# A change to a kernel

A Trainium2 kernel in Tile. Each change is traced through the code before it is run; then its result is given, and at the end why.

## The inputs

From the reference program:

~~~python
D_MODEL = 1024
BATCH = 1
SEQ = 1024
DEPTH = 1
HGRN_EXPAND = 128
HGRN_WIDTH = D_MODEL
HGRN_HEADS = HGRN_WIDTH // HGRN_EXPAND
HGRN_HEAD_V = HGRN_WIDTH // HGRN_HEADS
HGRN_CHUNK = 16
POOL_WINDOWS = (2, 4, 8, 16)
POOL_GROUPS = len(POOL_WINDOWS)
POOL_WIDTH = D_MODEL
POOL_GROUP_DIM = POOL_WIDTH // POOL_GROUPS
D_FF = 4 * D_MODEL
IN_COLS = 4 * HGRN_WIDTH + POOL_WIDTH + 2 * D_MODEL
DEEPNORM_ALPHA = (2.0 * DEPTH) ** 0.25
DEEPNORM_BETA = (8.0 * DEPTH) ** -0.25
LN_EPS = 1e-5
RMS_EPS = 1e-6
kernel_name = "hgrn2_multiscale_pool_gated_hybrid_deepnorm"
_drawn_inputs = setup_inputs
def setup_inputs(seed: int = 0) -> dict:
    key = jax.random.key(seed)
    ks = jax.random.split(key, 15)
    f32 = jnp.float32
    nrm = lambda k, s: jax.random.normal(k, s, f32)
    return {
        "x": nrm(ks[0], (BATCH, SEQ, D_MODEL)),
        "w_in": nrm(ks[1], (DEPTH, D_MODEL, IN_COLS)) * D_MODEL ** -0.5,
        "lb_logits": nrm(ks[2], (DEPTH + 1, HGRN_WIDTH)) * 0.5,
        "hgrn_norm_g": 1.0 + 0.05 * nrm(ks[3], (DEPTH, HGRN_WIDTH)),
        "w_a": nrm(ks[4], (DEPTH, HGRN_WIDTH, D_MODEL)) * HGRN_WIDTH ** -0.5,
        "w_pool": nrm(ks[5], (DEPTH, POOL_GROUPS, POOL_GROUP_DIM, POOL_GROUP_DIM)) * POOL_GROUP_DIM ** -0.5,
        "pool_scale": 1.0 + 0.05 * nrm(ks[6], (DEPTH, POOL_WIDTH)),
        "w_out": nrm(ks[7], (DEPTH, D_MODEL, D_MODEL)) * (D_MODEL ** -0.5) * DEEPNORM_BETA,
        "ln1_g": 1.0 + 0.05 * nrm(ks[8], (DEPTH, D_MODEL)),
        "ln1_b": 0.02 * nrm(ks[9], (DEPTH, D_MODEL)),
        "w_up": nrm(ks[10], (DEPTH, D_MODEL, D_FF)) * D_MODEL ** -0.5,
        "w_down": nrm(ks[11], (DEPTH, D_FF, D_MODEL)) * (D_FF ** -0.5) * DEEPNORM_BETA,
        "ln2_g": 1.0 + 0.05 * nrm(ks[12], (DEPTH, D_MODEL)),
        "ln2_b": 0.02 * nrm(ks[13], (DEPTH, D_MODEL)),
    }
def setup_inputs(seed=0):
    import zlib
    import numpy as np
    out = dict(_drawn_inputs(seed))
    spreads = {}
    factors = {'lb_logits': 6.24, 'hgrn_norm_g': 8.0, 'pool_scale': 4.593, 'ln1_b': 2.727, 'ln2_b': 2.755}
    for name, (base, spread) in spreads.items():
        noise = np.random.default_rng([zlib.crc32(name.encode()), seed]).standard_normal(out[name].shape)
        drawn = base * np.exp(spread * noise) if base else spread * noise
        out[name] = __import__('jax').numpy.asarray(drawn.astype(out[name].dtype))
    for name, factor in factors.items():
        out[name] = (out[name] * factor).astype(out[name].dtype)
    return out
~~~

## The kernel

This version passes the check below. Parts that the changes do not touch are left out, as marked.

~~~python
import math
from contextlib import ExitStack, nullcontext
import concourse.bass as bass
import concourse.tile as tile
from concourse import mybir
from concourse.masks import make_identity
from concourse._compat import with_exitstack
F32 = mybir.dt.float32
F32R = mybir.dt.float32r
U32 = mybir.dt.uint32
AF = mybir.ActivationFunctionType
ALU = mybir.AluOpType
_TC = dict(schedule_with_timeline_sim=True)
P = 128
S = 1024
D = 1024
FF = 4096
KT = D // P
HEADS = 8
HALF = 512
CH = HALF // P
SUB = 16
NB = HALF // SUB
HALO = 16
LINE = 16
WINDOWS = (2, 4, 8, 16)
ALPHA = 2.0 ** 0.25
LN_EPS = 1e-5
RMS_EPS = 1e-6
QSCALE = float(P) ** -0.5
PSUM = bass.MemoryType.PSUM
@with_exitstack
def tile_hybrid_block(
    ctx: ExitStack,
    tc: tile.TileContext,
    x: bass.AP,
# ... lines 37 to 45 left out
    w_up: bass.AP,
    w_down: bass.AP,
    ln2_g: bass.AP,
    ln2_b: bass.AP,
    out: bass.AP,
):
    nc = tc.nc
    V, A, G, PE = nc.vector, nc.scalar, nc.gpsimd, nc.tensor
    x2, out2 = x[0], out[0]
    w_in, w_a, w_out, w_up, w_down, w_pool = (
        t[0] for t in (w_in, w_a, w_out, w_up, w_down, w_pool)
    )
    const = ctx.enter_context(tc.tile_pool(name="const", bufs=1))
    pp = ctx.enter_context(tc.tile_pool(name="pp", bufs=4, space=PSUM))
    hd = ctx.enter_context(tc.tile_pool(name="hd", bufs=1, space=bass.MemoryType.DRAM))
    stat = ctx.enter_context(tc.tile_pool(name="stat", bufs=1))
    pad = ctx.enter_context(tc.tile_pool(name="pad", bufs=1, side="right"))
    G.memset(pad.tile([P, 24], F32, name="pad_top"), 0.0)
    act_scope, rows_scope, w_scope = ExitStack(), ExitStack(), ExitStack()
    act = act_scope.enter_context(tc.tile_pool(name="act", bufs=42))
    rows = rows_scope.enter_context(tc.tile_pool(name="rows", bufs=8, side="right"))
    wp = w_scope.enter_context(tc.tile_pool(name="wp", bufs=3, side="right"))
    seq = [0]
    def nm(s):
        seq[0] += 1
        return f"{s}_{seq[0]}"
    def act_tile():
        return act.tile([P, HALF], F32R, tag="act", name=nm("act"))
    def ps_tile(tag="pj", bufs=4):
        return pp.tile([P, HALF], F32, tag=tag, name=nm("ps_" + tag), bufs=bufs)
    def f(t):
        return t.bitcast(F32)
    def load_weight(src, shape, pool=None, tag="", bufs=3, urgent=True):
        n = shape[0] * shape[1]
        pool = pool or wp
        with tc.high_priority() if urgent else nullcontext():
            raw = wp.tile([P, 1024], F32, tag="raw", name=nm("raw"), bufs=2)
            hi = pool.tile([P, 1024], F32R, tag=tag + "wh", name=nm("wh"), bufs=bufs)
            lo = pool.tile([P, 1024], F32R, tag=tag + "wl", name=nm("wl"), bufs=bufs)
            nc.sync.dma_start(out=raw[:, :n].rearrange("p (a b) -> p a b", b=shape[1]), in_=src)
            A.copy(hi[:, :n], raw[:, :n])
            V.tensor_sub(lo[:, :n], raw[:, :n], f(hi[:, :n]))
        return tuple(t[:, :n].rearrange("p (a b) -> p a b", b=shape[1]) for t in (hi, lo))
    def load_cols(src, c0, kt=KT, ncols=P, **kw):
        return load_weight(src[:, c0 : c0 + ncols].rearrange("(k p) c -> p k c", p=P), (kt, ncols), **kw)
    def load_rows(src, r0, **kw):
        return load_weight(src[r0 : r0 + P, :].rearrange("p (k c) -> p k c", c=HALF), (2, HALF), **kw)
    def mm3(ps, terms):
        n = len(terms)
        for i, (wh, wl, xh, xl) in enumerate(terms):
            PE.matmul(ps, wh, xh, start=i == 0, stop=False)
            PE.matmul(ps, wh, xl, start=False, stop=False)
            PE.matmul(ps, wl, xh, start=False, stop=i == n - 1)
    def split_act(src):
        hi, lo = act_tile(), act_tile()
        A.copy(hi, src)
        V.tensor_sub(lo, src, f(hi))
        return hi, lo
    ident = const.tile([P, P], F32, name="ident")
    make_identity(nc, ident)
    cmask = const.tile([P, P], F32, name="cmask")
# ... lines 107 to 111 left out
    eps_rms = const.tile([P, 1], F32, name="eps_rms")
    G.memset(eps_rms, RMS_EPS)
    eps_ln = const.tile([P, 1], F32, name="eps_ln")
    G.memset(eps_ln, LN_EPS)
    inv_n = const.tile([P, HALO], F32, name="inv_n")
    for i in range(HALO):
        G.memset(inv_n[:, i : i + 1], 1.0 / (i + 1))
    xh = [[None] * KT for _ in range(2)]
    xl = [[None] * KT for _ in range(2)]
    def split_x(u, rt, th, tl, step=CH, banks=False):
        for k in range(KT):
            th[u][k], tl[u][k] = act_tile(), act_tile()
        for c0 in range(0, CH, step):
            w = slice(c0 * P, (c0 + step) * P)
            for k in range(KT):
                ps = ps_tile("hg" if k % 2 and banks else "tr", 2)
                for c in range(c0, c0 + step):
                    PE.transpose(ps[:, c * P : (c + 1) * P], rt[c][:, k * P : (k + 1) * P], ident)
                A.copy(th[u][k][:, w], ps[:, w])
                V.tensor_sub(tl[u][k][:, w], ps[:, w], f(th[u][k][:, w]))
    rt = []
    for t in range(8):
        rt.append(rows.tile([P, D], F32, tag="rows", name=nm("xr")))
        nc.sync.dma_start(out=rt[t], in_=x2[t * P : (t + 1) * P, :])
        if t == 0:
            early = {D: load_cols(w_in, D, urgent=False)}
    split_x(0, rt[:CH], xh, xl, 2, True)
    early[0] = load_cols(w_in, 0, urgent=False)
    split_x(1, rt[CH:], xh, xl, CH, True)
    prm_r = f(act_tile())[0:32, 0:P]
    nc.sync.dma_start(out=prm_r[0:16, :], in_=lb_logits.rearrange("l (j p) -> (l j) p", p=P))
    nc.sync.dma_start(out=prm_r[16:24, :], in_=hgrn_norm_g[0].rearrange("(j p) -> j p", p=P))
    nc.sync.dma_start(out=prm_r[24:32, :], in_=pool_scale[0].rearrange("(j p) -> j p", p=P))
    prm = const.tile([P, 32], F32, name="prm")
    ps = ps_tile("tr", 2)
    PE.transpose(ps[:, 0:32], prm_r, ident[0:32, 0:32])
    V.tensor_copy(prm, ps[:, 0:32])
    g_col, pscale = prm[:, 16:24], prm[:, 24:32]
    lb = const.tile([P, 8], F32, name="lb")
    one_lb = const.tile([P, 8], F32, name="one_lb")
    e01 = const.tile([P, 16], F32, name="e01")
# ... lines 153 to 160 left out
    with tc.tile_pool(name="tmp", bufs=1, side="right") as tmp:
        starts = tmp.tile([P, NB, SUB], F32, name="starts")
        G.memset(starts, 0.0)
        G.memset(starts[:, :, 0:1], 1.0)
        att = [tmp.tile([P, CH, P], F32, name=f"att{i}") for i in range(2)]
        for t in att:
            G.memset(t, 0.0)
        def tt(tag, bufs=1):
            return tmp.tile([P, HALF], F32, tag=tag, name=nm(tag), bufs=bufs)
        def tw(tag, bufs=1):
            width = HALF + (HALO if tag == "sig" else 2 * HALO)
            return tmp.tile([P, width], F32, tag=tag, name=nm(tag), bufs=bufs)[:, : HALO + HALF]
        def small(tag, shape, bufs=2):
            n = math.prod(shape[1:])
            t = tmp.tile([P, max(n, LINE)], F32, tag=tag, name=nm(tag), bufs=bufs)[:, :n]
            return t if len(shape) == 2 else t.rearrange("p (a b) -> p a b", b=shape[2])
        def project(c0, evac):
            wh, wl = early[c0] if c0 in early else load_cols(w_in, c0)
            for u in range(2):
                ps = ps_tile()
                n = HALF // 2 if c0 == D and u == 0 else HALF
                for w in (slice(i, i + n) for i in range(0, HALF, n)):
                    mm3(ps[:, w], [(wh[:, k], wl[:, k], xh[u][k][:, w], xl[u][k][:, w]) for k in range(KT)])
                with tc.high_priority():
                    evac(u, ps)
        def head_inputs(h):
            fs, qs, og = [], [], []
            def ev_f(u, ps):
                t = tw("sig", 4)[:, :HALF]
                A.activation(t, ps, AF.Sigmoid)
                V.tensor_scalar(t, t, one_lb[:, h : h + 1], lb[:, h : h + 1], ALU.mult, ALU.add)
                fs.append(t)
            def ev_q(u, ps):
                t = tt("q", 3)
                A.activation(t, ps, AF.Sigmoid)
                V.scalar_tensor_tensor(t, ps, QSCALE, t, ALU.mult, ALU.mult)
                qs.append(t)
            def ev_og(u, ps):
                t = tt("og", 3)
                A.activation(t, ps, AF.Sigmoid)
                og.append(t)
            project(1 * D + h * P, ev_f)
            project(0 * D + h * P, ev_q)
            project(3 * D + h * P, ev_og)
            return fs, qs, og
        def pair_values(h):
            ws = [
                load_weight(
                    w_in[k4 * P : (k4 + 4) * P, 2 * D + h * P : 2 * D + (h + 2) * P].rearrange("(k p) c -> p k c", p=P),
# ... lines 210 to 214 left out
            for u in range(2):
                v = tmp.tile([P, CH, 2, P], F32, tag="v", name=nm("v"), bufs=3)
# ... lines 217 to 227 left out
        def blk(t):
            return t.rearrange("p (b s) -> p b s", s=SUB)
        def pair(t):
            return t.rearrange("p (b e s) -> p b e s", e=2, s=SUB)
        def half64(t, e):
            return t.rearrange("p (c e b s) -> p c e b s", e=2, b=2, s=2 * SUB)[:, :, e]
        def bc(a, shape):
            return a.unsqueeze(len(a.shape)).to_broadcast(shape)
        def hgrn(h, u, ft, q, v, og, state):
# ... lines 237 to 242 left out
            T = small("T", [P, NB])
# ... lines 244 to 277 left out
            q64 = tmp.tile([P, CH, 2, 32], F32, tag="q64", name=nm("q64"))
            k64 = tmp.tile([P, CH, 2, 32], F32, tag="k64", name=nm("k64"))
# ... lines 280 to 288 left out
            pt = ps_tile("tr", 2)
# ... lines 290 to 293 left out
            ds = ps_tile("hg", 2)
# ... lines 295 to 304 left out
            sc = ps_tile("hg", 2)
# ... lines 306 to 327 left out
            o = ps_tile("hg", 2)
# ... lines 329 to 345 left out
            pt = ps_tile("tr", 2)
# ... lines 347 to 351 left out
        def apply_w_a(hp, parts):
            ws = [load_rows(w_a, (hp + i) * P) for i in range(2)]
            for j in range(8):
                if m[j] is None:
                    m[j] = rows.tile([P, S], F32, tag="rows", name=nm("m"))
# ... lines 357 to 370 left out
        parts = {}
# ... lines 372 to 388 left out
                def ev_pv(u, ps):
                    t = tw("sig", 4)
                    if u == 0:
                        G.memset(t[:, 0:HALO], 0.0)
                    else:
                        G.tensor_copy(t[:, 0:HALO], pv[i][0][:, HALF:])
                    A.copy(t[:, HALO:], ps)
                    pv[i][u] = t
# ... lines 397 to 401 left out
        for g, win in enumerate(WINDOWS):
# ... lines 403 to 405 left out
            for u in range(2):
                for i in range(2):
                    cur = pv[i][u]
                    for lev in range(g + 1):
                        s = 1 << lev
                        nx = tw("tA" if lev % 2 == 0 else "tC")
                        lo = 2 * s - 1
                        V.tensor_add(nx[:, lo:], cur[:, lo:], cur[:, lo - s : HALO + HALF - s])
                        cur = nx
                    pd = tt("tD")
# ... lines 416 to 419 left out
                    hl = tmp.tile([P, 2, HALF], F32R, tag="v", name=nm("pl"), bufs=3)
                    hi, lo = hl[:, 0], hl[:, 1]
                    A.copy(hi, pd)
                    V.tensor_sub(lo, pd, f(hi))
                    pl[u][i] = (hi, lo)
            wph, wpl = load_cols(w_pool[g], 0, kt=2, ncols=256)
            for i in range(2):
                j = 2 * g + i
                gb = [None, None]
                def ev_gb(u, ps):
                    gb[u] = tt("og", 3)
                    A.activation(gb[u], ps, AF.Sigmoid)
                def ev_ga(u, ps):
                    t = tt("tE")
                    A.activation(t, ps, AF.Sigmoid)
                    mu = m[j][:, u * HALF : (u + 1) * HALF]
                    V.tensor_mul(mu, mu, t)
                project(6 * D + j * P, ev_gb)
                project(5 * D + j * P, ev_ga)
                for u in range(2):
                    ps = ps_tile()
                    mm3(ps, [
                        (wph[:, c, i * P : (i + 1) * P], wpl[:, c, i * P : (i + 1) * P], *pl[u][c])
                        for c in range(2)
                    ])
                    V.scalar_tensor_tensor(gb[u], ps, pscale[:, j : j + 1], gb[u], ALU.mult, ALU.mult)
                    mu = m[j][:, u * HALF : (u + 1) * HALF]
                    V.tensor_add(mu, mu, gb[u])
                    merged[u][j] = split_act(mu)
    def stats(t, cc, st):
        V.bn_stats(st[:, cc], t[:, cc * HALF : (cc + 1) * HALF])
    def layer_norm(t, st, gamma, beta, fast=0):
        mv = stat.tile([P, 4], F32, tag="lmv", name=nm("lmv"), bufs=4)
        mean, rstd = mv[:, 0:1], mv[:, 2:3]
        V.bn_aggr(mv[:, 0:2], st)
        A.activation(rstd, mv[:, 1:2], AF.Sqrt, bias=eps_ln)
        if fast:
            parts = [slice(i, i + D // fast) for i in range(0, D, D // fast)]
            for w in parts:
                V.scalar_tensor_tensor(t[:, w], t[:, w], mean, gamma[:, w], ALU.subtract, ALU.mult)
            V.reciprocal(rstd, rstd)
            for w in parts:
                V.scalar_tensor_tensor(t[:, w], t[:, w], rstd, beta[:, w], ALU.mult, ALU.add)
            return
        V.reciprocal(rstd, rstd)
        V.tensor_scalar(mv[:, 3:4], mean, rstd, -1.0, ALU.mult, ALU.mult)
        A.activation(t, t, AF.Identity, bias=mv[:, 3:4], scale=rstd)
        V.tensor_mul(t, t, gamma)
        G.tensor_add(t, t, beta)
    def stat_tile():
        return stat.tile([P, 2, 6], F32, tag="lst", name=nm("lst"), bufs=8)
    def ln_params(pool, **srcs):
        out = []
        for name, src in srcs.items():
            out.append(pool.tile([P, D], F32, tag="ln_" + name, name="ln_" + name))
            nc.scalar.dma_start(out=out[-1], in_=src.to_broadcast([P, D]))
        return out
    NP = FF // P // 2
    hid = [[hd.tile([P, HALF], F32, tag=f"h{i}_{s}", name=f"h{i}_{s}") for s in range(7)] for i in range(NP)]
    xd = [hd.tile([P, D], F32, tag=f"x{t}", name=f"x{t}") for t in range(8)]
    r = [None] * 8
    xc = {name: [None] * CH for name in ("a11", "a12", "a22", "s1", "s2", "s3", "s4")}
    xf = {name: [None] * CH for name in ("a11", "a12")}
    def split(src, tile_of):
        hi, lo = tile_of(), tile_of()
        A.copy(hi, src)
        V.tensor_sub(lo, src, f(hi))
        return hi, lo
    def transposed(u, k):
        ps = ps_tile("tr", 2)
        for c in range(CH):
            PE.transpose(ps[:, c * P : (c + 1) * P], r[u * CH + c][:, k * P : (k + 1) * P], ident)
        return ps
    def first_tokens():
        for k in range(KT):
            name, kp = ("a11", "a12")[k // CH], k % CH
            ps = transposed(0, k)
            xc[name][kp] = split(ps, act_tile)
            xf[name][kp] = f(act_tile())
            A.copy(xf[name][kp], ps)
    def second_tokens():
        s1 = []
        for kp in range(CH):
            ps = transposed(1, kp)
            a21 = f(act_tile())
            A.copy(a21, ps)
            ps = transposed(1, kp + CH)
            xc["a22"][kp] = split(ps, xx_tile)
            s1.append(f(act_tile()))
            V.tensor_add(s1[kp], a21, ps)
            V.tensor_sub(a21, xf["a11"][kp], a21)
            xc["s3"][kp] = split(a21, xx_tile)
            s2 = xf["a11"][kp]
            V.tensor_sub(s2, s1[kp], s2)
            xc["s2"][kp] = split(s2, act_tile)
            V.tensor_sub(xf["a12"][kp], xf["a12"][kp], s2)
        for kp in range(CH):
            xc["s1"][kp] = split(s1[kp], act_tile)
        for kp in range(CH):
            xc["s4"][kp] = split(xf["a12"][kp], act_tile)
    xx = act_scope.enter_context(tc.tile_pool(name="xx", bufs=1, reuse_waits="tile"))
    n_x = [0]
    def xx_tile():
        n_x[0] += 1
        return act_tile() if n_x[0] > 15 else xx.tile([P, HALF], F32R, tag="x", name=nm("x"), bufs=15)
    with tc.tile_pool(name="wo", bufs=1, side="right", reuse_waits="tile") as mp:
        moving = dict(pool=mp, tag="m", bufs=2)
        st1 = [None] * 8
        for cc in range(2):
            wo = []
            for k2 in range(0, KT, 2):
                hi, lo = load_weight(
                    w_out[k2 * P : (k2 + 2) * P, cc * HALF : (cc + 1) * HALF].rearrange("(k p) c -> p k c", p=P),
                    (2, HALF), **({} if (cc * 8 + k2) // 2 in (0, 1, 2, 5, 6, 7) else moving),
                )
                for k in range(2):
                    wo.append((hi[:, k], lo[:, k]))
            if cc == 0:
                g1, b1 = ln_params(mp, g1=ln1_g, b1=ln1_b)
            for t in range(8):
                u, c = divmod(t, CH)
                if cc == 0:
                    r[t] = rows.tile([P, D], F32, tag="rows", name=nm("r"))
                    st1[t] = stat_tile()
                    nc.sync.dma_start(out=r[t], in_=x2[t * P : (t + 1) * P, :])
                ps = ps_tile()
                w = slice(c * P, (c + 1) * P)
                mm3(ps, [(merged[u][k][0][:, w], merged[u][k][1][:, w], *wo[k]) for k in range(KT)])
                rc = r[t][:, cc * HALF : (cc + 1) * HALF]
                V.scalar_tensor_tensor(rc, rc, ALPHA, ps, ALU.mult, ALU.add)
                stats(r[t], cc, st1[t])
                if cc == 1:
                    layer_norm(r[t], st1[t], g1, b1, 2 if c >= CH - 2 else 0)
                    nc.sync.dma_start(out=xd[t], in_=r[t])
                    if t == CH - 1:
                        first_tokens()
        second_tokens()
    w_scope.close()
    rows_scope.close()
    first_w = ctx.enter_context(tc.tile_pool(name="fw", bufs=1, side="right", reuse_waits="tile"))
    def down_rows(pool, b, g):
        raw = pool.tile([P, 4, D], F32, tag="draw", name=nm("draw"), bufs=2)
        r0 = (b * M + g * 2) * 2 * P
        for k in range(0, 4, 2):
            nc.sync.dma_start(
                out=raw[:, k : k + 2], in_=w_down[r0 + k * P : r0 + (k + 2) * P, :].rearrange("(k p) c -> p k c", p=P)
            )
        v = raw.rearrange("p (g s) (n c) -> p g s n c", s=2, n=2)
        return [v[:, :, s, n] for s in range(2) for n in range(2)]
    M = 4
    with tc.tile_pool(name="up", bufs=1, side="right", reuse_waits="tile") as up:
        def c_tile():
            return up.tile([P, HALF], F32, tag="c", name=nm("c"), bufs=8)
        def w_raw(i):
            raw = []
            for kh in range(2):
                t = up.tile([P, CH, 2, P], F32, tag="raw", name=nm("raw"), bufs=2)
                nc.sync.dma_start(
                    out=t.rearrange("p k n c -> p k (n c)"),
                    in_=w_up[kh * HALF : (kh + 1) * HALF, i * 2 * P : (i + 1) * 2 * P].rearrange("(k p) c -> p k c", p=P),
                )
                raw += [t[:, :, 0], t[:, :, 1]]
            return raw
        def w_part(src):
            return split(src, lambda: up.tile([P, CH, P], F32R, tag="w", name=nm("w"), bufs=14))
        def w_diff(a, b):
            t = up.tile([P, CH, P], F32, tag="t", name=nm("t"), bufs=3)
            V.tensor_sub(t, a, b)
            return t
        def prod(ps, w, name, first):
            wh, wl = w
            for k, (th, tl) in enumerate(xc[name]):
                PE.matmul(ps, wh[:, k], th, start=first and k == 0, stop=False, skip_group_check=True)
                PE.matmul(ps, wh[:, k], tl, start=False, stop=False, skip_group_check=True)
                PE.matmul(ps, wl[:, k], th, start=False, stop=k == CH - 1, skip_group_check=True)
        def copied(ps):
            t = c_tile()
            A.copy(t, ps)
            return t
        def added(a, ps):
            V.tensor_add(a, a, ps)
            return a
        def relu2(t, src):
            A.activation(t, src, AF.Relu)
            A.activation(t, t, AF.Square)
            return t
        for i in range(NP):
            b11, b12, b21, b22 = w_raw(i)
            pa, pc, pz = ps_tile(), ps_tile(), ps_tile("hg", 2)
            with tc.high_priority() if i < 2 else nullcontext():
                w1, w2 = w_part(b11), w_part(b21)
            prod(pa, w1, "a11", True)
            c11 = copied(pa)
            prod(pc, w2, "a12", True)
            if i == NP - 2:
                ws0 = [down_rows(first_w, 0, g) for g in range(2)]
            t1 = w_diff(b12, b11)
            t2 = w_diff(b22, t1)
            prod(pa, w_part(t2), "s2", False)
            h11 = relu2(added(c11, pc), c11)
            c21 = copied(pa)
            prod(pz, w_part(w_diff(b22, b12)), "s3", True)
            c22 = copied(pz)
            prod(pa, w_part(t1), "s1", False)
            V.tensor_sub(t2, b21, t2)
            prod(pz, w_part(t2), "a22", False)
            h22 = relu2(added(c22, pa), c22)
            prod(pa, w_part(b22), "s4", False)
            h21 = relu2(added(c21, pz), c21)
            h12 = relu2(c_tile(), pa)
            def put(slot, t):
                nc.sync.dma_start(out=hid[i][slot], in_=t)
            s1 = c_tile()
            V.tensor_add(s1, h21, h22)
            put(4, s1)
            put(3, h22)
            V.tensor_sub(h21, h11, h21)
            put(5, h21)
            put(0, h11)
            s2 = c_tile()
            V.tensor_sub(s2, s1, h11)
            put(2, s2)
            s4 = c_tile()
            V.tensor_sub(s4, h12, s2)
            put(1, h12)
            put(6, s4)
    act_scope.close()
    with (
        tc.tile_pool(name="dn", bufs=1, reuse_waits="tile") as dn,
        tc.tile_pool(name="dr", bufs=1, side="right", reuse_waits="tile") as dr,
    ):
        def d_tile(tag, bufs, dt=F32):
            return (dn if tag == "dt" else dr).tile([P, 2, HALF], dt, tag=tag, name=nm(tag), bufs=bufs)
        def d_split(src, tag):
            return split(src, lambda: d_tile(tag, 8, F32R))
        def d_diff(a, b):
            t = d_tile("dt", 5)
            V.tensor_sub(t, a, b)
            return t
        touched = set()
        def add_to(t, n, ps):
            y = r[t][:, n * HALF : (n + 1) * HALF]
            if (t, n) not in touched:
                V.scalar_tensor_tensor(y, y, ALPHA, ps, ALU.mult, ALU.add)
                touched.add((t, n))
            else:
                V.tensor_add(y, y, ps)
        steps = (
            ("p1", 0, 1, True, (0, 0)), ("p6", 2, 1, False, (1, 0)), ("p7", 5, 0, True, (1, 1)),
            ("p4", 3, 0, False, (1, 0)), ("p5", 4, 1, False, (1, 1)), ("p2", 1, 0, True, (0, 0)),
            ("p3", 6, 1, False, (0, 1)),
        )
        NBLK = NP // M
        for b in range(NBLK):
            banks = [
                [ps_tile() for _ in range(CH)],
                [ps_tile(tag, 2) for tag in ("hg", "hg", "tr", "tr")],
            ]
            if b % 2:
                banks.reverse()
            ws = [down_rows(dn if b % 2 else first_w, b, g) for g in range(2)] if b else ws0
            if b == 0:
                for t in range(8):
                    r[t] = dn.tile([P, D], F32, tag="y", name=nm("y"), bufs=8)
                    nc.gpsimd.dma_start(out=r[t], in_=xd[t])
            t1, t2 = [None] * 2, [None] * 2
            for name, slot, chain, fresh, (u, nh) in steps:
                ops = []
                for g in range(2):
                    hf = d_tile("hf", 3)
                    for p in range(2):
                        nc.sync.dma_start(out=hf[:, p], in_=hid[b * M + g * 2 + p][slot])
                    hp = d_split(hf, "dh")
                    b11, b12, b21, b22 = ws[g]
                    if name == "p6":
                        t1[g] = d_diff(b12, b11)
                        t2[g] = d_diff(b22, t1[g])
                    elif name == "p4":
                        V.tensor_sub(t2[g], b21, t2[g])
                    src = dict(p1=b11, p2=b21, p6=t2[g], p5=t1[g], p4=t2[g], p3=b22).get(name)
                    if name == "p7":
                        src = d_diff(b22, b12)
                    ops.append((*hp, *d_split(src, "dw")))
                last = b == NBLK - 1
                if last and name == "p1":
                    g2, b2 = ln_params(dn, g2=ln2_g, b2=ln2_b)
                for c in range(CH):
                    ps = banks[1 - chain][c]
                    w = slice(c * P, (c + 1) * P)
                    for n in range(M):
                        hh, hl, wh, wl = (t[:, n % 2] for t in ops[n // 2])
                        PE.matmul(ps, hh[:, w], wh, start=fresh and n == 0, stop=False, skip_group_check=True)
                        PE.matmul(ps, hh[:, w], wl, start=False, stop=False, skip_group_check=True)
                        PE.matmul(ps, hl[:, w], wh, start=False, stop=n == M - 1, skip_group_check=True)
                    t = u * CH + c
                    add_to(t, nh, ps)
                    if last and name in ("p5", "p3"):
                        st = stat_tile()
                        for cc in range(2):
                            stats(r[t], cc, st)
                        layer_norm(r[t], st, g2, b2, 2 if t == CH - 1 else 1)
                        for q, eng in enumerate((nc.sync, nc.scalar) if t == CH - 1 else (nc.sync,)):
                            w = slice(q * HALF, (q + 1) * HALF if t == CH - 1 else D)
                            eng.dma_start(out=out2[t * P : (t + 1) * P, w], in_=r[t][:, w])
_INS = [
    "x", "w_in", "lb_logits", "hgrn_norm_g", "w_a", "w_pool", "pool_scale", "w_out",
    "ln1_g", "ln1_b", "w_up", "w_down", "ln2_g", "ln2_b",
]
_OUTS = [((1, 1024, 1024), "float32")]
def kernel(**inputs):
    import numpy as _np
    import concourse.bacc as _bacc
    import concourse.tile as _tile
    from concourse import mybir as _mybir
    from concourse.bass_utils import run_bass_kernel_spmd as _run
    nc = _bacc.Bacc("TRN2", target_bir_lowering=False, num_devices=1)
    arrays, args = {}, []
    for name in _INS:
        a = _np.ascontiguousarray(inputs[name])
        arrays[f"in_{name}_dram"] = a
        args.append(nc.dram_tensor(f"in_{name}_dram", a.shape, _mybir.dt.from_np(a.dtype), kind="ExternalInput").ap())
    for i, (shape, dtype) in enumerate(_OUTS):
        dt = _mybir.dt.from_np(_np.dtype(dtype))
        args.append(nc.dram_tensor(f"out_{i}_dram", shape, dt, kind="ExternalOutput").ap())
    with _tile.TileContext(nc, **_TC) as tc:
        tile_hybrid_block(tc, *args)
    r = _run(nc, [arrays], core_ids=[0])
# ... lines 747 to 749 left out
~~~

## The check

Each version is built for the chip and then run in the instruction-level simulator with its race detector on. The run must end, and the outputs must be finite and agree with the reference within bounds. A version can fail by a data race, a semaphore race, a deadlock, NaN or inf, wrong values, a read of memory that it has not written, or a refusal by the build. The simulator fills memory that was never written with NaN and refuses most reads of bytes that still belong to an earlier tile. Tile gives a tile its slot at its first write; tiles of one tag take their slots in the order in which the code first writes them, while other ready work may be reordered; a deadlock over slots is found when the kernel is built. The race detector takes semaphore waits and drains, with what follows from them, as order. Queue order serves between TensorE's matmuls and transposes, except in the row-tile case below; on another engine it does not order a compute instruction's write after an earlier compute instruction's read, whatever the distance. It also counts as data races, when nothing orders them, two engines on one PSUM bank and 32-partition quadrant, reads included; two matmuls from different row tiles of one tiling mode into one bank and quadrant; and two Pool instructions in which different Q7 cores both read or both write the same 16 partitions, the cores being counted from each operand's start partition. A wait on an engine's compute instruction covers its earlier compute instructions. Most reads of SBUF or PSUM bytes last written under another tensor's name are refused, padding included.

## Change 1, to the kernel above

~~~diff
--- before.py
+++ after.py
@@ -61,8 +61,8 @@
     stat = ctx.enter_context(tc.tile_pool(name="stat", bufs=1))
     pad = ctx.enter_context(tc.tile_pool(name="pad", bufs=1, side="right"))
     G.memset(pad.tile([P, 24], F32, name="pad_top"), 0.0)
-    act_scope, rows_scope, w_scope = ExitStack(), ExitStack(), ExitStack()
-    act = act_scope.enter_context(tc.tile_pool(name="act", bufs=42))
+    rows_scope, w_scope = ExitStack(), ExitStack()
+    act = ctx.enter_context(tc.tile_pool(name="act", bufs=21))
     rows = rows_scope.enter_context(tc.tile_pool(name="rows", bufs=8, side="right"))
     wp = w_scope.enter_context(tc.tile_pool(name="wp", bufs=3, side="right"))
     seq = [0]
@@ -70,7 +70,7 @@
         seq[0] += 1
         return f"{s}_{seq[0]}"
     def act_tile():
-        return act.tile([P, HALF], F32R, tag="act", name=nm("act"))
+        return act.tile([P, 2, HALF], F32R, tag="act", name=nm("act"))
     def ps_tile(tag="pj", bufs=4):
         return pp.tile([P, HALF], F32, tag=tag, name=nm("ps_" + tag), bufs=bufs)
     def f(t):
@@ -97,7 +97,8 @@
             PE.matmul(ps, wh, xl, start=False, stop=False)
             PE.matmul(ps, wl, xh, start=False, stop=i == n - 1)
     def split_act(src):
-        hi, lo = act_tile(), act_tile()
+        t = act_tile()
+        hi, lo = t[:, 0], t[:, 1]
         A.copy(hi, src)
         V.tensor_sub(lo, src, f(hi))
         return hi, lo
@@ -120,7 +121,8 @@
     xl = [[None] * KT for _ in range(2)]
     def split_x(u, rt, th, tl, step=CH, banks=False):
         for k in range(KT):
-            th[u][k], tl[u][k] = act_tile(), act_tile()
+            t = act_tile()
+            th[u][k], tl[u][k] = t[:, 0], t[:, 1]
         for c0 in range(0, CH, step):
             w = slice(c0 * P, (c0 + step) * P)
             for k in range(KT):
@@ -138,7 +140,7 @@
     split_x(0, rt[:CH], xh, xl, 2, True)
     early[0] = load_cols(w_in, 0, urgent=False)
     split_x(1, rt[CH:], xh, xl, CH, True)
-    prm_r = f(act_tile())[0:32, 0:P]
+    prm_r = f(act_tile())[0:32, 0, 0:P]
     nc.sync.dma_start(out=prm_r[0:16, :], in_=lb_logits.rearrange("l (j p) -> (l j) p", p=P))
     nc.sync.dma_start(out=prm_r[16:24, :], in_=hgrn_norm_g[0].rearrange("(j p) -> j p", p=P))
     nc.sync.dma_start(out=prm_r[24:32, :], in_=pool_scale[0].rearrange("(j p) -> j p", p=P))
@@ -478,50 +480,47 @@
     hid = [[hd.tile([P, HALF], F32, tag=f"h{i}_{s}", name=f"h{i}_{s}") for s in range(7)] for i in range(NP)]
     xd = [hd.tile([P, D], F32, tag=f"x{t}", name=f"x{t}") for t in range(8)]
     r = [None] * 8
-    xc = {name: [None] * CH for name in ("a11", "a12", "a22", "s1", "s2", "s3", "s4")}
-    xf = {name: [None] * CH for name in ("a11", "a12")}
+    xx = ctx.enter_context(tc.tile_pool(name="xx", bufs=8))
+    xp = {name: [None] * CH for name in ("a11", "a12", "a22", "s1", "s2", "s3", "s4")}
+    def xx_tile():
+        return xx.tile([P, 2, HALF], F32R, tag="x", name=nm("x"))
     def split(src, tile_of):
         hi, lo = tile_of(), tile_of()
         A.copy(hi, src)
         V.tensor_sub(lo, src, f(hi))
         return hi, lo
+    def split_into(t, src):
+        A.copy(t[:, 0], src)
+        V.tensor_sub(t[:, 1], src, f(t[:, 0]))
     def transposed(u, k):
         ps = ps_tile("tr", 2)
         for c in range(CH):
             PE.transpose(ps[:, c * P : (c + 1) * P], r[u * CH + c][:, k * P : (k + 1) * P], ident)
         return ps
     def first_tokens():
-        for k in range(KT):
-            name, kp = ("a11", "a12")[k // CH], k % CH
-            ps = transposed(0, k)
-            xc[name][kp] = split(ps, act_tile)
-            xf[name][kp] = f(act_tile())
-            A.copy(xf[name][kp], ps)
+        for kp in range(CH):
+            xp["s4"][kp] = act_tile()
+            for i, name in enumerate(("a11", "a12")):
+                ps = transposed(0, i * CH + kp)
+                xp[name][kp] = xx_tile()
+                A.copy(f(xp["s4"][kp])[:, i], ps)
+                split_into(xp[name][kp], ps)
     def second_tokens():
-        s1 = []
+        s1, s2, s3, s4 = (xp[name] for name in ("s1", "s2", "s3", "s4"))
         for kp in range(CH):
-            ps = transposed(1, kp)
-            a21 = f(act_tile())
-            A.copy(a21, ps)
+            s3[kp], s1[kp], s2[kp], xp["a22"][kp] = (act_tile() for _ in range(4))
+            a11, a12, a21 = f(s4[kp])[:, 0], f(s4[kp])[:, 1], f(s3[kp])[:, 1]
+            A.copy(a21, transposed(1, kp))
             ps = transposed(1, kp + CH)
-            xc["a22"][kp] = split(ps, xx_tile)
-            s1.append(f(act_tile()))
-            V.tensor_add(s1[kp], a21, ps)
-            V.tensor_sub(a21, xf["a11"][kp], a21)
-            xc["s3"][kp] = split(a21, xx_tile)
-            s2 = xf["a11"][kp]
-            V.tensor_sub(s2, s1[kp], s2)
-            xc["s2"][kp] = split(s2, act_tile)
-            V.tensor_sub(xf["a12"][kp], xf["a12"][kp], s2)
-        for kp in range(CH):
-            xc["s1"][kp] = split(s1[kp], act_tile)
-        for kp in range(CH):
-            xc["s4"][kp] = split(xf["a12"][kp], act_tile)
-    xx = act_scope.enter_context(tc.tile_pool(name="xx", bufs=1, reuse_waits="tile"))
-    n_x = [0]
-    def xx_tile():
-        n_x[0] += 1
-        return act_tile() if n_x[0] > 15 else xx.tile([P, HALF], F32R, tag="x", name=nm("x"), bufs=15)
+            V.tensor_add(f(s1[kp])[:, 1], a21, ps)
+            split_into(xp["a22"][kp], ps)
+            V.tensor_sub(f(s2[kp])[:, 1], f(s1[kp])[:, 1], a11)
+            V.tensor_sub(a21, a11, a21)
+            V.tensor_sub(a12, a12, f(s2[kp])[:, 1])
+            split_into(s2[kp], f(s2[kp])[:, 1])
+        for t in (s3, s1, s4):
+            for kp in range(CH):
+                split_into(t[kp], f(t[kp])[:, 1])
     with tc.tile_pool(name="wo", bufs=1, side="right", reuse_waits="tile") as mp:
         moving = dict(pool=mp, tag="m", bufs=2)
         st1 = [None] * 8
@@ -556,17 +555,17 @@
         second_tokens()
     w_scope.close()
     rows_scope.close()
-    first_w = ctx.enter_context(tc.tile_pool(name="fw", bufs=1, side="right", reuse_waits="tile"))
-    def down_rows(pool, b, g):
-        raw = pool.tile([P, 4, D], F32, tag="draw", name=nm("draw"), bufs=2)
-        r0 = (b * M + g * 2) * 2 * P
-        for k in range(0, 4, 2):
-            nc.sync.dma_start(
-                out=raw[:, k : k + 2], in_=w_down[r0 + k * P : r0 + (k + 2) * P, :].rearrange("(k p) c -> p k c", p=P)
-            )
-        v = raw.rearrange("p (g s) (n c) -> p g s n c", s=2, n=2)
-        return [v[:, :, s, n] for s in range(2) for n in range(2)]
+    fw = ctx.enter_context(tc.tile_pool(name="fw", bufs=1, reuse_waits="tile"))
     M = 4
+    def down_rows(pool, b):
+        out = []
+        rows_of = w_down[b * M * 2 * P : (b + 1) * M * 2 * P, :].rearrange("(n s p) c -> s p n c", s=2, p=P)
+        for s in range(2):
+            t = pool.tile([P, M, D], F32, tag="draw", name=nm("draw"), bufs=2)
+            for n in range(0, M, 2):
+                nc.sync.dma_start(out=t[:, n : n + 2], in_=rows_of[s][:, n : n + 2])
+            out.append(t)
+        return out
     with tc.tile_pool(name="up", bufs=1, side="right", reuse_waits="tile") as up:
         def c_tile():
             return up.tile([P, HALF], F32, tag="c", name=nm("c"), bufs=8)
@@ -583,12 +582,13 @@
         def w_part(src):
             return split(src, lambda: up.tile([P, CH, P], F32R, tag="w", name=nm("w"), bufs=14))
         def w_diff(a, b):
-            t = up.tile([P, CH, P], F32, tag="t", name=nm("t"), bufs=3)
+            t = up.tile([P, CH, P], F32, tag="t", name=nm("t"), bufs=2)
             V.tensor_sub(t, a, b)
             return t
         def prod(ps, w, name, first):
             wh, wl = w
-            for k, (th, tl) in enumerate(xc[name]):
+            for k in range(CH):
+                th, tl = xp[name][k][:, 0], xp[name][k][:, 1]
                 PE.matmul(ps, wh[:, k], th, start=first and k == 0, stop=False, skip_group_check=True)
                 PE.matmul(ps, wh[:, k], tl, start=False, stop=False, skip_group_check=True)
                 PE.matmul(ps, wl[:, k], th, start=False, stop=k == CH - 1, skip_group_check=True)
@@ -612,7 +612,7 @@
             c11 = copied(pa)
             prod(pc, w2, "a12", True)
             if i == NP - 2:
-                ws0 = [down_rows(first_w, 0, g) for g in range(2)]
+                ws0 = down_rows(fw, 0)
             t1 = w_diff(b12, b11)
             t2 = w_diff(b22, t1)
             prod(pa, w_part(t2), "s2", False)
@@ -643,20 +643,15 @@
             V.tensor_sub(s4, h12, s2)
             put(1, h12)
             put(6, s4)
-    act_scope.close()
-    with (
-        tc.tile_pool(name="dn", bufs=1, reuse_waits="tile") as dn,
-        tc.tile_pool(name="dr", bufs=1, side="right", reuse_waits="tile") as dr,
-    ):
-        def d_tile(tag, bufs, dt=F32):
-            return (dn if tag == "dt" else dr).tile([P, 2, HALF], dt, tag=tag, name=nm(tag), bufs=bufs)
-        def d_split(src, tag):
-            return split(src, lambda: d_tile(tag, 8, F32R))
-        def d_diff(a, b):
-            t = d_tile("dt", 5)
-            V.tensor_sub(t, a, b)
-            return t
+        def high_low(tile_of):
+            return tile_of(), tile_of()
+        dh = [high_low(act_tile) for _ in range(4)]
+        dw = [high_low(act_tile) for _ in range(4)]
+        t1, t2 = high_low(lambda: f(act_tile())), high_low(lambda: f(act_tile()))
         touched = set()
+        def turn(ring):
+            ring.append(ring.pop(0))
+            return ring[-1]
         def add_to(t, n, ps):
             y = r[t][:, n * HALF : (n + 1) * HALF]
             if (t, n) not in touched:
@@ -664,63 +659,83 @@
                 touched.add((t, n))
             else:
                 V.tensor_add(y, y, ps)
+        def quarters(ws, g):
+            return [ws[s][:, g * 2 : g * 2 + 2, n * HALF : (n + 1) * HALF] for s in range(2) for n in range(2)]
+        def parts(hi, lo, src):
+            A.copy(hi, src)
+            V.tensor_sub(lo, src, f(hi))
+            return hi, lo
         steps = (
             ("p1", 0, 1, True, (0, 0)), ("p6", 2, 1, False, (1, 0)), ("p7", 5, 0, True, (1, 1)),
-            ("p4", 3, 0, False, (1, 0)), ("p5", 4, 1, False, (1, 1)), ("p2", 1, 0, True, (0, 0)),
-            ("p3", 6, 1, False, (0, 1)),
+            ("p4", 3, 0, False, (1, 0)), ("p5", 4, 1, False, (1, 1)), ("p3", 6, 1, False, (0, 1)),
+            ("p2", 1, 0, True, (0, 0)),
         )
         NBLK = NP // M
-        for b in range(NBLK):
-            banks = [
-                [ps_tile() for _ in range(CH)],
-                [ps_tile(tag, 2) for tag in ("hg", "hg", "tr", "tr")],
-            ]
-            if b % 2:
-                banks.reverse()
-            ws = [down_rows(dn if b % 2 else first_w, b, g) for g in range(2)] if b else ws0
-            if b == 0:
-                for t in range(8):
-                    r[t] = dn.tile([P, D], F32, tag="y", name=nm("y"), bufs=8)
-                    nc.gpsimd.dma_start(out=r[t], in_=xd[t])
-            t1, t2 = [None] * 2, [None] * 2
-            for name, slot, chain, fresh, (u, nh) in steps:
-                ops = []
-                for g in range(2):
-                    hf = d_tile("hf", 3)
-                    for p in range(2):
-                        nc.sync.dma_start(out=hf[:, p], in_=hid[b * M + g * 2 + p][slot])
-                    hp = d_split(hf, "dh")
-                    b11, b12, b21, b22 = ws[g]
-                    if name == "p6":
-                        t1[g] = d_diff(b12, b11)
-                        t2[g] = d_diff(b22, t1[g])
-                    elif name == "p4":
-                        V.tensor_sub(t2[g], b21, t2[g])
-                    src = dict(p1=b11, p2=b21, p6=t2[g], p5=t1[g], p4=t2[g], p3=b22).get(name)
-                    if name == "p7":
-                        src = d_diff(b22, b12)
-                    ops.append((*hp, *d_split(src, "dw")))
-                last = b == NBLK - 1
-                if last and name == "p1":
-                    g2, b2 = ln_params(dn, g2=ln2_g, b2=ln2_b)
-                for c in range(CH):
-                    ps = banks[1 - chain][c]
-                    w = slice(c * P, (c + 1) * P)
-                    for n in range(M):
-                        hh, hl, wh, wl = (t[:, n % 2] for t in ops[n // 2])
-                        PE.matmul(ps, hh[:, w], wh, start=fresh and n == 0, stop=False, skip_group_check=True)
-                        PE.matmul(ps, hh[:, w], wl, start=False, stop=False, skip_group_check=True)
-                        PE.matmul(ps, hl[:, w], wh, start=False, stop=n == M - 1, skip_group_check=True)
-                    t = u * CH + c
-                    add_to(t, nh, ps)
-                    if last and name in ("p5", "p3"):
-                        st = stat_tile()
-                        for cc in range(2):
-                            stats(r[t], cc, st)
-                        layer_norm(r[t], st, g2, b2, 2 if t == CH - 1 else 1)
-                        for q, eng in enumerate((nc.sync, nc.scalar) if t == CH - 1 else (nc.sync,)):
-                            w = slice(q * HALF, (q + 1) * HALF if t == CH - 1 else D)
-                            eng.dma_start(out=out2[t * P : (t + 1) * P, w], in_=r[t][:, w])
+        banks = [[ps_tile() for _ in range(CH)], [ps_tile(tag, 2) for tag in ("hg", "hg", "tr", "tr")]]
+        ws = ws0
+        def step(b, name, slot, chain, fresh):
+            ops = []
+            for g in range(2):
+                (hh, hl), (wh, wl) = turn(dh), turn(dw)
+                for p in range(2):
+                    nc.sync.dma_start(out=f(hl)[:, p], in_=hid[b * M + g * 2 + p][slot])
+                b11, b12, b21, b22 = quarters(ws, g)
+                if name == "p6":
+                    V.tensor_sub(t1[g], b12, b11)
+                    V.tensor_sub(t2[g], b22, t1[g])
+                elif name == "p4":
+                    V.tensor_sub(t2[g], b21, t2[g])
+                elif name == "p7":
+                    V.tensor_sub(f(wl), b22, b12)
+                src = dict(p1=b11, p2=b21, p6=t2[g], p7=f(wl), p5=t1[g], p4=t2[g], p3=b22)[name]
+                ops.append((*parts(hh, hl, f(hl)), *parts(wh, wl, src)))
+            for c in range(CH):
+                ps = banks[1 - chain][c]
+                w = slice(c * P, (c + 1) * P)
+                for n in range(M):
+                    hh, hl, wh, wl = (t[:, n % 2] for t in ops[n // 2])
+                    PE.matmul(ps, hh[:, w], wh, start=fresh and n == 0, stop=False, skip_group_check=True)
+                    PE.matmul(ps, hh[:, w], wl, start=False, stop=False, skip_group_check=True)
+                    PE.matmul(ps, hl[:, w], wh, start=False, stop=n == M - 1, skip_group_check=True)
+                yield c, ps
+        def load_y(u):
+            for t in range(u * CH, u * CH + CH):
+                r[t] = f(xx_tile()).rearrange("p a b -> p (a b)")
+                nc.gpsimd.dma_start(out=r[t], in_=xd[t])
+        name, slot, chain, fresh, (u, nh) = steps[0]
+        done = list(step(0, name, slot, chain, fresh))
+        load_y(0)
+        for c, ps in done:
+            add_to(c, nh, ps)
+        load_y(1)
+    dr = ctx.enter_context(tc.tile_pool(name="dr", bufs=1, side="right", reuse_waits="tile"))
+    dh[2:2] = [high_low(lambda: dr.tile([P, 2, HALF], F32R, tag="dh", name=nm("dh"), bufs=4)) for _ in range(2)]
+    for b in range(NBLK):
+        if b:
+            ws = ws_nxt
+        last = b == NBLK - 1
+        for i, (name, slot, chain, fresh, (u, nh)) in enumerate(steps):
+            if b == 0 and i == 0:
+                continue
+            if i == 2 and not last:
+                ws_nxt = down_rows(fw if b % 2 else dr, b + 1)
+            if i == 2 and last:
+                g2, b2 = ln_params(dr, g2=ln2_g, b2=ln2_b)
+            for c, ps in step(b, name, slot, chain, fresh):
+                t = u * CH + c
+                add_to(t, nh, ps)
+                if last and name == "p3":
+                    st1[t] = stat_tile()
+                    stats(r[t], 1, st1[t])
+                if last and name in ("p5", "p2"):
+                    if name == "p5":
+                        st1[t] = stat_tile()
+                        stats(r[t], 1, st1[t])
+                    stats(r[t], 0, st1[t])
+                    layer_norm(r[t], st1[t], g2, b2, 2 if t == CH - 1 else 1)
+                    for q, eng in enumerate((nc.sync, nc.scalar) if t == CH - 1 else (nc.sync,)):
+                        w = slice(q * HALF, (q + 1) * HALF if t == CH - 1 else D)
+                        eng.dma_start(out=out2[t * P : (t + 1) * P, w], in_=r[t][:, w])
 _INS = [
     "x", "w_in", "lb_logits", "hgrn_norm_g", "w_a", "w_pool", "pool_scale", "w_out",
     "ln1_g", "ln1_b", "w_up", "w_down", "ln2_g", "ln2_b",
~~~

### Trace

1. Hunks in order.
- `act` moves to `ctx`, 21 slots of `[P, 2, HALF]` F32R (4096 B) instead of 42 of 2048 B; `act_scope` is gone.
- `split_act`, `split_x`: hi and lo are halves of one `act` tile; `prm_r` gains index 0.
- `xx` becomes a `ctx` pool, `bufs=8`, 4096 B tiles; `first_tokens` and `second_tokens` use `xp`, with in-place `split_into`.
- `fw` replaces `first_w`, now on the left; `down_rows` returns two `[P, 4, D]` tiles of tag `draw`.
- Tag `t` in `up` drops to `bufs=2`; `prod` reads `xp`.
- `dn` is removed; `dh`, `dw`, `t1`, `t2` are persistent `act` tiles; p3 and p2 swap; `banks` are allocated once; step p1 of block 0 runs inside `up`; `r[t]` comes from `xx`; `dr` opens afterwards.

2. `act` slots in the first half. `split_x` takes 8 tiles per `u`, 16 in all; `prm_r` takes 1 and is released after its transpose. Five slots are free. Lines of hgrn and apply_w_a are left out; any use of `act_tile` there is not visible.
`merged[u][j] = split_act(mu)` takes 16 tiles that live until the `w_out` matmuls. Do they fit beside x? The x tiles are read by `project(6 * D + j * P, ...)` and `project(5 * D + j * P, ...)` up to j = 7. Merged tiles for j = 0..6 number 14. 16 + 14 = 30 exceeds 21, but the passing code has 32 + 28 = 60 against 42, the same ratio. This count disagrees with a passing constant.

3. Resolving it. Tile "gives a tile its slot at its first write", and other ready work may be reordered. The split of `mu` has no later dependents until `w_out`; `m[j]` lives in `rows` and stays. `gb` (tag `og`) is freed by `V.tensor_add(mu, mu, gb[u])`, which precedes the split. So the sixth merged tile waits while projections j = 3..7 go ahead, then x frees. In slots: old 10 spare halves = 5 pairs; new 5 spare tiles. Progress holds in both.

4. `act` during `w_out`. All 16 merged tiles are live through cc = 0. At cc = 1, merged[0] is last read at t = 3, merged[1] at t = 7.
`first_tokens` after t = 3: 8 `act` live (merged[1]) + 4 `s4` = 12; `xx` takes a11, a12 × 4 = 8 of 8.
`second_tokens`: merged[1] is released after t = 7; s4 4 + 16 new = 20 of 21. The first writes per kp come in order s3, s1, a22, s2, while allocation order is s3, s1, s2, a22; with a slot for each tile, no cycle arises.

5. In-place splits. `split_into(s2[kp], f(s2[kp])[:, 1])`: `A.copy` writes half 0 from half 1, then `V.tensor_sub` writes half 1 = src − hi at identical addresses, an exact overlap. Is a source overwritten before another reader? s2 half 1 is read by `V.tensor_sub(a12, a12, f(s2[kp])[:, 1])` first. a11 (s4 half 0) is read by both subtractions before the final loop overwrites it. s1 half 1 is read for s2 before its split. Values: s1 = a21 + a22, s2 = s1 − a11, s3 = a11 − a21, s4 = a12 − s2, as before. Tile tracks these read-then-write edges. `ps` is read by V and A, and Tile serialises two engines on a bank.

6. Tag `t`, `bufs=2`. Per trip: t1, t2, and `w_diff(b22, b12)`, three tiles. t1 is read by `w_diff(b22, t1)` and `w_part(t1)`; t2 lives to the later `w_part(t2)`. The third tile is written in code before `w_part(t1)`, so it needs t1's slot. Does `w_part(t1)` depend on the third tile? Its tiles have tag `w`, and tiles of one tag are first written in code order: `w_part(w_diff(b22, b12))` allocates its hi and lo before those of `w_part(t1)`.

7. Following that chain for i = 0. Order of `w` first writes: w1 hi, lo; w2 hi, lo; t2 hi, lo; diff3 hi, lo; t1 hi, lo; t2' hi, lo; b22 hi, lo.
- diff3's `V.tensor_sub(t, a, b)` needs a `t` slot; both are held, by t1 and t2.
- t1 is released after `A.copy(hi, src)` and `V.tensor_sub(lo, ...)` of `w_part(t1)`; these are first writes of `w` tiles behind diff3 hi and lo.
- diff3 hi is written by `A.copy(hi, src)`, which reads diff3.
- t2 is released only after the second `w_part(t2)`, later still in tag `w`.
The 14 slots of `w` do not help: the block is the order, not the count. The cycle diff3 → t1 release → `w` order → diff3 closes on trip 0 on every schedule. With `bufs=3` diff3 had its own slot.

8. Space, which the build might meet earlier. Per partition, `up` phase. Left: act 21 × 4096 = 86016, xx 32768, fw 2 × 16384 = 32768, total 151552. `up`: c 16384, raw 8192, w 28672, t 4096, total 57344. Sum 208896. Old: act 86016 + xx 30720 + fw 32768 + up 59392 = 208896. Identical, so it fits; the cut to `t` pays exactly for the larger `xx`.
`w_out` phase: `xx` grows by 2048 B beside rows 32768, wp 32768 (raw 8192, wh and wl 24576), mp 24576: 86016 + 32768 + 90112 = 208896, equal to the total above. `fw` opens after rows and wp close.
Down phase: 151552 + dr (dh 16384, draw 32768, ln 8192 = 57344) = 208896. The same total again.

9. Down phase slots. 16 + 4 = 20 `act` tiles; xp's 16 + 4 are released after the last `prod`. dh/dw for p1 need four tiles per g, available as s2, s3, s1 free up. `xx` frees after a11 and a12 of i = 15, then holds 8 `r`. `banks` takes 4 `pj` + 2 `hg` + 2 `tr` = 8 banks after the last pa, pc, pz readers. `down_rows(fw, 2)` at b = 1 needs ws0 released at the end of b = 0; it is.

10. Down indices. `(n s p) c` gives row n·256 + s·128 + p within block b; pair b·4 + n matches `hid[b * M + g * 2 + p]`. `quarters` yields b11, b12, b21, b22 by (s, n). The steps: chain 1 holds p1, +p6, +p5, +p3 and goes to (0,1); p2 is fresh on chain 0 after p4 was added. Before, p2 also started fresh on chain 0. `add_to` totals match. On the last block, (0,1) is complete at p3 and (0,0) at p2, so the stats order is right; rows 4–7 finish at p4 and p5. `f(hl)` is written by DMA, then split in place; p7 writes `f(wl)` before its split. The Trainium skill, "PSUM — Partial Sum Buffer", states that `first_mm` clears bits over its own bank; each `ps` owns a bank, so no chain clears another.

11. Weighing. Space equals the passing `up` total in each phase counted, and values and PSUM chains agree. The slot cycle of step 7 is certain on every schedule and is found at build time, before any simulation. A refusal over float32 writes into F32R tiles that matmuls later read would depend on unknown builder behaviour and ranks below. The forecast is a deadlock over tag `t`.

Verdict before the run: it deadlocks (chance of passing: 8 in 100).

### Result

The version deadlocked.

~~~text
DeadlockException: Deadlock detected!
Tile x_1649_10356 (needed by I-10357, InstDMACopy from kernel.py::704) is waiting for a slot of tag 'x' of pool 'xx' (bufs=8); all of that tag's slots are held by x_1105_7395, x_1107_7404, x_1110_7414, x_1112_7423, x_1115_7433, x_1117_7442, x_1120_7452, x_1122_7461.
Tile draw_1663_10914 (needed by I-10915, InstDMACopy from kernel.py::566) is waiting for a slot of tag 'draw' of pool 'fw' (bufs=2); all of that tag's slots are held by draw_1571_9987, draw_1572_9990.
Tile raw_1184_7892 (needed by I-7893, InstDMACopy from kernel.py::576) is waiting for a slot of tag 'raw' of pool 'up' (bufs=2); all of that tag's slots are held by raw_1155_7734, raw_1156_7736.
Tile t_1170_7800 (needed by I-7801, InstTensorTensor from kernel.py::586) is waiting for a slot of tag 't' of pool 'up' (bufs=2); all of that tag's slots are held by t_1165_7775, t_1166_7777.
If the tiles on a line above must be live at the same time, raise bufs= for their tag or give some of them another tag.
  line 759, in kernel: with _tile.TileContext(nc, **_TC) as tc:
~~~

## Trying a fix

Steps 6 and 7 found this fault. The fourth line of the message is their cycle: t_1170 waits on tag 't' (bufs=2), held by t_1165 and t_1166. The waits for raw_1184, x_1649 and draw_1663 follow from the stopped trip. One repair is to let t1 release its slot before the third difference needs one.

~~~diff
--- before.py
+++ after.py
@@ -619,7 +619,8 @@
             h11 = relu2(added(c11, pc), c11)
             c21 = copied(pa)
+            wt1 = w_part(t1)
             prod(pz, w_part(w_diff(b22, b12)), "s3", True)
             c22 = copied(pz)
-            prod(pa, w_part(t1), "s1", False)
+            prod(pa, wt1, "s1", False)
             V.tensor_sub(t2, b21, t2)
             prod(pz, w_part(t2), "a22", False)
~~~

The split of t1 now precedes the third difference in tag w, so t1 frees its slot without waiting for that difference. A trip still makes seven pairs for 14 w slots, and product order and the space total of 208896 bytes stay. The main risk is a later fault that the deadlock hid, in the in-place splits or the persistent tiles of the down phase. Their counts, 20 of 21 act tiles and eight banks, fit, so a pass is likelier. Chance of passing: 77 in 100.

The patched version was refused by the build.

~~~text
DOES NOT COMPILE: [INTERNAL_ERROR] [NCC_INLA001] Unhandled exception with message: === BIR verification failed ===
Reason: Instruction output is consumed by FP32r matmult I-7783 but is not rounded to FP32r
Instruction: I-7627
Opcode: TensorTensor
Instruction Source: (TensorTensor: I-7627)Source Kernel "kernel:"File "kernel.py",line 517
Output index: 0
Argument AP:
Access Pattern: [[1024,128],[1,512]]
Offset: 512
Memory Location: {act_1133_7611}@SB<0,39040>(128x4096)#Internal DebugInfo: <act_1133_7611||[128, 2, 512]>
[cut]
~~~

### A second try, on top of the first

The first fault is gone: the slots resolve, and the deadlock had hidden this refusal. The message is cut after its Memory Location line. I-7627, a TensorTensor at line 517, is V.tensor_sub(f(s2[kp])[:, 1], f(s1[kp])[:, 1], a11). It writes plain F32 at offset 512 of act_1133, a tile that prod passes to F32R matmuls such as I-7783. The later in-place split does not excuse it. The change put the same slip into s1, s3 and s4, and likely equally refused is the p7 difference in f(wl). These unrounded sources need tiles that no F32R matmul reads. Rounding them in place would lose the low part, so staging tiles are used, taken from the existing act and dr slots because each phase counted above already totals 208896 bytes.

~~~diff
--- before.py
+++ after.py
@@ -483,4 +483,5 @@
     xx = ctx.enter_context(tc.tile_pool(name="xx", bufs=8))
     xp = {name: [None] * CH for name in ("a11", "a12", "a22", "s1", "s2", "s3", "s4")}
+    plain = [None] * CH
     def xx_tile():
         return xx.tile([P, 2, HALF], F32R, tag="x", name=nm("x"))
@@ -500,26 +501,25 @@
     def first_tokens():
         for kp in range(CH):
-            xp["s4"][kp] = act_tile()
+            plain[kp] = f(act_tile())
             for i, name in enumerate(("a11", "a12")):
                 ps = transposed(0, i * CH + kp)
                 xp[name][kp] = xx_tile()
-                A.copy(f(xp["s4"][kp])[:, i], ps)
+                A.copy(plain[kp][:, i], ps)
                 split_into(xp[name][kp], ps)
     def second_tokens():
-        s1, s2, s3, s4 = (xp[name] for name in ("s1", "s2", "s3", "s4"))
         for kp in range(CH):
-            s3[kp], s1[kp], s2[kp], xp["a22"][kp] = (act_tile() for _ in range(4))
-            a11, a12, a21 = f(s4[kp])[:, 0], f(s4[kp])[:, 1], f(s3[kp])[:, 1]
+            t = f(act_tile())
+            a11, a12, a21, s1 = plain[kp][:, 0], plain[kp][:, 1], t[:, 0], t[:, 1]
             A.copy(a21, transposed(1, kp))
             ps = transposed(1, kp + CH)
-            V.tensor_add(f(s1[kp])[:, 1], a21, ps)
+            V.tensor_add(s1, a21, ps)
+            xp["a22"][kp] = act_tile()
             split_into(xp["a22"][kp], ps)
-            V.tensor_sub(f(s2[kp])[:, 1], f(s1[kp])[:, 1], a11)
             V.tensor_sub(a21, a11, a21)
-            V.tensor_sub(a12, a12, f(s2[kp])[:, 1])
-            split_into(s2[kp], f(s2[kp])[:, 1])
-        for t in (s3, s1, s4):
-            for kp in range(CH):
-                split_into(t[kp], f(t[kp])[:, 1])
+            V.tensor_sub(a11, s1, a11)
+            V.tensor_sub(a12, a12, a11)
+            for name, src in (("s3", a21), ("s1", s1), ("s2", a11), ("s4", a12)):
+                xp[name][kp] = act_tile()
+                split_into(xp[name][kp], src)
     with tc.tile_pool(name="wo", bufs=1, side="right", reuse_waits="tile") as mp:
         moving = dict(pool=mp, tag="m", bufs=2)
@@ -647,5 +647,7 @@
         def high_low(tile_of):
             return tile_of(), tile_of()
-        dh = [high_low(act_tile) for _ in range(4)]
+        dh = [high_low(act_tile) for _ in range(3)]
+        hfs = [f(act_tile()) for _ in range(2)]
+        diff = f(act_tile())
         dw = [high_low(act_tile) for _ in range(4)]
         t1, t2 = high_low(lambda: f(act_tile())), high_low(lambda: f(act_tile()))
@@ -678,7 +680,7 @@
             ops = []
             for g in range(2):
-                (hh, hl), (wh, wl) = turn(dh), turn(dw)
+                (hh, hl), (wh, wl), hf = turn(dh), turn(dw), turn(hfs)
                 for p in range(2):
-                    nc.sync.dma_start(out=f(hl)[:, p], in_=hid[b * M + g * 2 + p][slot])
+                    nc.sync.dma_start(out=hf[:, p], in_=hid[b * M + g * 2 + p][slot])
                 b11, b12, b21, b22 = quarters(ws, g)
                 if name == "p6":
@@ -688,7 +690,7 @@
                     V.tensor_sub(t2[g], b21, t2[g])
                 elif name == "p7":
-                    V.tensor_sub(f(wl), b22, b12)
-                src = dict(p1=b11, p2=b21, p6=t2[g], p7=f(wl), p5=t1[g], p4=t2[g], p3=b22)[name]
-                ops.append((*parts(hh, hl, f(hl)), *parts(wh, wl, src)))
+                    V.tensor_sub(diff, b22, b12)
+                src = dict(p1=b11, p2=b21, p6=t2[g], p7=diff, p5=t1[g], p4=t2[g], p3=b22)[name]
+                ops.append((*parts(hh, hl, hf), *parts(wh, wl, src)))
             for c in range(CH):
                 ps = banks[1 - chain][c]
@@ -711,5 +713,8 @@
         load_y(1)
     dr = ctx.enter_context(tc.tile_pool(name="dr", bufs=1, side="right", reuse_waits="tile"))
-    dh[2:2] = [high_low(lambda: dr.tile([P, 2, HALF], F32R, tag="dh", name=nm("dh"), bufs=4)) for _ in range(2)]
+    def dr_tile():
+        return dr.tile([P, 2, HALF], F32R, tag="dh", name=nm("dh"), bufs=4)
+    dh[1:1] = [high_low(dr_tile)]
+    hfs[0:0] = [f(dr_tile()) for _ in range(2)]
     for b in range(NBLK):
         if b:
~~~

Every F32R matmul operand on these paths now has only F32R writers. In second_tokens the last kp peaks at 21 act tiles, because the a21 and s1 tile is released before s4 needs its slot. The down phase holds 6 + 8 + 4 + 2 + 1 = 21 act tiles and four in dr, so space is unchanged. With no spare slot, a hidden deadlock or a later refusal is the main risk; the counts favour a pass. Chance of passing: 77 in 100.

The patched version passed the check.

The run confirms both patches together, though not on a chip. The slot cycle and the refusal are cured: the split of `t1` frees its slot, and unrounded values have tiles of their own. Given up are the in-place splits, the DMA straight into `hl`, and two of the six `dh` pairs; both p7 differences of a step share `diff`. Tag `t` at `bufs=3` would also break the cycle, for 2048 bytes above the 208896 counted for the `up` phase; whether that fits was not run.

## Why change 1 failed

Two rules decide the case. The check's text gives the first: tiles of one tag are first written in code order. So a slot freed only by a later `w` pair cannot serve a tile that an earlier `w` pair reads. The first kernel has the same three differences in the same order, protected by `bufs=3`.

The build's message gives the second: an instruction output that an FP32r matmul consumes must be rounded to FP32r. The refused instruction's plain F32 value was to be overwritten by the split before any matmul read it, and the build refused it all the same. The first kernel kept such values in tiles of their own: `xf`, `a21` and `s1` from `act_tile()`, and the tags `hf` and `dt`. Only the split wrote the F32R tiles that matmuls read.

On a chip. The build stops while the instructions are being ordered, so no program exists and nothing reaches a chip.

The trace in hindsight. Step 7 decided the first fault. Step 11 named the second, float32 writes into F32R tiles that matmuls later read, but ranked it below the deadlock. The deadlock came first and hid it. Steps 5 and 10 followed the in-place splits for values and order, and did not ask which dtype each write gives.

Steps 2 and 3 rested on left-out hgrn and apply_w_a lines; no `act` tile is listed as waiting. Step 8's 208896 recounts, but omits `const`, `stat` and `pad`. The patched version keeps that sum and passed. It also kept the swap of p3 and p2 and the single allocation of `banks`, so steps 9 and 10 stand on those points. The DMA into `f(hl)` and the p7 write into `f(wl)` were never named in a message; both were replaced without a run that tested them alone.

To carry over. When a change lowers `bufs` on a tag, list that tag's tiles in one trip with each one's last reader, and check whether the reader that frees a slot writes a tile of another tag that comes, in code order, after a tile depending on the waiting one. When a change reuses an F32R tile as scratch, list every writer of it: one plain F32 write can be enough for a refusal if an FP32r matmul reads that tile, even where a rounded write comes between.
